# A change to a kernel

A Trainium2 kernel in raw Bass. Each change is traced through the code before it is run; then its result is given, and at the end why.

## The inputs

From the reference program:

~~~python
D_MODEL = 1024
BATCH = 1
SEQ = 512
DEPTH = 2
EPS = 1e-6
NEG_INF = -1e30
RET_HEADS = 4
RET_DK = 128
RET_DV = 128
RET_CHUNK = 128
RET_ROPE_BASE = 10000.0
SG_GROUPS = 4
SG_DIM = 128
SG_CHUNK = 128
DIL_PAIRS = ((128, 1), (512, 4), (2048, 16))
DIL_HEADS = 4
DIL_HD = 128
DIL_BLOCK = 128
N_DIL = 3
RET_KW = RET_HEADS * RET_DK
RET_W = RET_HEADS * RET_DV
SG_W = SG_GROUPS * SG_DIM
DIL_W = DIL_HEADS * DIL_HD
BRANCH_W = 512
N_BRANCH = 3
D_FF = ((8 * D_MODEL + 3 * 256 - 1) // (3 * 256)) * 256
IN_SPLITS = (RET_KW, RET_KW, RET_W, RET_W, SG_W, SG_W,
             N_DIL * DIL_W, N_DIL * DIL_W, N_DIL * DIL_W, N_BRANCH * D_MODEL)
N_IN = 10752
kernel_name = "hybrid_retention_gmlp_dilated_attention_trunk"
_drawn_inputs = setup_inputs
def setup_inputs(seed: int = 0) -> dict:
    key = jax.random.key(seed)
    ks = jax.random.split(key, 16)
    f32 = jnp.float32
    nrm = lambda k, shape: jax.random.normal(k, shape, f32)
    x = nrm(ks[0], (BATCH, SEQ, D_MODEL))
    g_mix = 1.0 + 0.02 * nrm(ks[1], (DEPTH, D_MODEL))
    w_in = nrm(ks[2], (DEPTH, D_MODEL, N_IN)) * D_MODEL ** -0.5
    ret_norm_g = 1.0 + 0.02 * nrm(ks[3], (DEPTH, RET_W))
    sg_ln_g = 1.0 + 0.02 * nrm(ks[4], (DEPTH, SG_W))
    sg_ln_b = 0.02 * nrm(ks[5], (DEPTH, SG_W))
    sg_w = nrm(ks[6], (DEPTH, SG_GROUPS, SG_CHUNK, SG_CHUNK)) * SG_CHUNK ** -0.5
    sg_b = 1.0 + 0.02 * nrm(ks[7], (DEPTH, SG_GROUPS, SG_CHUNK))
    dil_q_norm_g = 1.0 + 0.02 * nrm(ks[8], (DEPTH, DIL_HD))
    dil_k_norm_g = 1.0 + 0.02 * nrm(ks[9], (DEPTH, DIL_HD))
    w_branch = nrm(ks[10], (DEPTH, N_BRANCH, BRANCH_W, D_MODEL)) * BRANCH_W ** -0.5
    w_o = nrm(ks[11], (DEPTH, D_MODEL, D_MODEL)) * D_MODEL ** -0.5
    g_ffn = 1.0 + 0.02 * nrm(ks[12], (DEPTH, D_MODEL))
    w_gate_up = nrm(ks[13], (DEPTH, D_MODEL, 2 * D_FF)) * D_MODEL ** -0.5
    w_down = nrm(ks[14], (DEPTH, D_FF, D_MODEL)) * D_FF ** -0.5
    return {"x": x, "g_mix": g_mix, "w_in": w_in, "ret_norm_g": ret_norm_g,
            "sg_ln_g": sg_ln_g, "sg_ln_b": sg_ln_b, "sg_w": sg_w, "sg_b": sg_b,
            "dil_q_norm_g": dil_q_norm_g, "dil_k_norm_g": dil_k_norm_g,
            "w_branch": w_branch, "w_o": w_o, "g_ffn": g_ffn,
            "w_gate_up": w_gate_up, "w_down": w_down}
def setup_inputs(seed=0):
    import zlib
    import numpy as np
    out = dict(_drawn_inputs(seed))
    spreads = {}
    factors = {'ret_norm_g': 6.644,
     'sg_ln_g': 8.0,
     'sg_ln_b': 7.469,
     'sg_b': 5.884,
     'dil_q_norm_g': 8.0,
     'dil_k_norm_g': 8.0,
     'g_ffn': 2.948}
    for name, (base, spread) in spreads.items():
        noise = np.random.default_rng([zlib.crc32(name.encode()), seed]).standard_normal(out[name].shape)
        drawn = base * np.exp(spread * noise) if base else spread * noise
        out[name] = jnp.asarray(drawn.astype(out[name].dtype))
    for name, factor in factors.items():
        out[name] = (out[name] * factor).astype(out[name].dtype)
    return out
~~~

## The kernel

This version passes the check below. Parts that the changes do not touch are left out, as marked.

~~~python
from contextlib import ExitStack
import numpy as np
import concourse.bass as bass
from concourse import mybir
P = 128
D_MODEL = 1024
SEQ = 512
DEPTH = 2
EPS = 1e-6
HEADS = 4
N_GROUP = 3
D_FF = 2816
KT = D_MODEL // P
BLK = SEQ // P
# ... lines 15 to 23 left out
PART_SLOTS = 3
# ... lines 25 to 28 left out
F32R = mybir.dt.float32r
BF16 = mybir.dt.bfloat16
def tiles_of_layer():
# ... lines 32 to 38 stand in the diff
        out = []
        for n in range(0, KT, 2):
            out += [("gate", branch, n), ("gate", branch, n + 1), ("proj", branch, n), ("proj", branch, n + 1)]
# ... lines 42 to 55 left out
QUICK = (("a11", "b11"), ("s2", "t2"), ("a12", "b21"), ("s1", "t1"), ("s3", "t3"), ("s4", "b22"), ("a22", "t4"))
# ... lines 57 to 60 left out
TILES = tiles_of_layer()
AT = {t: i for i, t in enumerate(TILES)}
# ... lines 63 to 70 left out
BLOCKS, SLABS = blocks_of_tiles()
# ... lines 72 to 83 left out
SOURCE, _, B12_ROW, HOST_ROWS = sources()
FIRST_USE = {s: min(i for i, b in enumerate(BLOCKS) if any(x[0] == s for x in b)) for s in range(SLABS)}
LAST_BLOCK = {b[0]: (i, b) for i, bs in enumerate(BLOCKS) for b in bs}
PART_SLOT = [s % PART_SLOTS for s in range(SLABS - PART_SLOTS)] + list(range(PART_SLOTS))
SLOT_BEFORE = [next((u for u in range(s - 1, -1, -1) if PART_SLOT[u] == PART_SLOT[s]), SLABS - PART_SLOTS + s)
               for s in range(SLABS)]
SPLIT_AHEAD = 2
# ... lines 91 to 97 stand in the diff
assert all(d % PHASES == 0 and w >= SEQ for w, d in DILATIONS[1:])
SCORE_BLOCKS = [(0, b, kb) for b in range(BLK) for kb in range(max(b - 1, 0), b + 1)]
SCORE_BLOCKS += [(g, r, r) for g in range(1, N_GROUP) for r in range(PHASES)]
# ... lines 101 to 115 left out
def schedule():
    pre = {i: [] for i in range(len(TILES))}
    post = {i: [] for i in range(len(TILES))}
    for h in range(HEADS):
        t = AT["k", h, 0]
        for j in range(N_GROUP):
            post[t + j] += [("square", "ck", h, j), ("split_sq", "ck", h, j)]
            pre[t + ((2, 4, 4) if h > 0 else (3, 4, 4))[j]] += [("rowstat", "ck", h, j), ("rowstd", "ck", h, j)]
# ... lines 124 to 158 stand in the diff
        post[t + 5 + b] += [("ln", b)]
    for g in range(HEADS):
        post[AT["gate", 0, 2 + 2 * g] if g < 3 else AT["gate", 1, 0]] += [("mix", g), ("high", "ys", g), ("low", "ys", g)]
# ... lines 162 to 164 left out
            post[tile] += [("high", "h", which, n), ("low", "h", which, n), ("square", "n", which, n)]
# ... lines 166 to 187 left out
    steps, split = [], SPLIT_AHEAD
    for i in range(len(TILES)):
# ... lines 190 to 194 left out
        splits = []
# ... lines 196 to 212 left out
        elif i in AFTER_NORM:
            w = AFTER_NORM.index(i)
            steps += [("main", i, 0, KT)] + splits + later
            splits, later = [], []
            steps += [("main", i + 1, 0, STAT_AT), ("stat", "n", w), ("rstd", "n", w),
                      ("main", i + 1, STAT_AT, BCAST_AT), ("bcast", "n", w), ("keep_rstd", w),
# ... lines 219 to 225 stand in the diff
STAT_AT, BCAST_AT = 3, 6
AFTER_NORM = (AT["k", 0, 0], AT["fgate", 0, 0])
AHEAD_OF_NORM = 2
STEPS = schedule()
def keys(kind, *starts):
    return [s[1:] for s in STEPS if s[0] == kind and (not starts or s[1] in starts)]
class Signal:
    def __init__(self, sem, events, ahead=()):
        self.sem = sem
# ... lines 235 to 239 left out
    def at(self, base, *key):
        if "next" in key:
            key = key[1:] if key[0] == "next" else tuple(0 if k == "next" else k for k in key)
            return base + STRIDE + self.number[key]
        return base + self.number[key]
T_USERS = []
# ... lines 246 to 252 left out
SQ_KEYS = keys("square")
# ... lines 254 to 260 left out
def build(nc, x_in, weights, sums_dram, gain_first, vecs, spatial, rows, rotation, decay, masks, ident_in, pairs_dram, out):
    with ExitStack() as ctx:
        def sb(name, shape, dt=F32):
            return ctx.enter_context(nc.sbuf_tensor(name, shape, dt))
        def signal(name, events, ahead=()):
            return Signal(ctx.enter_context(nc.semaphore(name)), events, ahead)
# ... lines 267 to 270 left out
        h_high = sb("h_high", [P, KT, SEQ], F32R)
        h_low = sb("h_low", [P, KT, SEQ], F32R)
        def over(name, offset, shape, dt):
            return nc.alloc_sbuf_tensor_at(name, shape, dt, offset=offset)
        row_bytes = 4 * SEQ
        in_high_at = nc.sbuf_base
        in_high = sb("in_high", [P, 12, SEQ], F32R)
        in_low_at = nc.sbuf_base
# ... lines 279 to 284 stand in the diff
        s_low = over("s_low", work_at + 8 * row_bytes, [P, 4, 4, 2 * P], F32R)
        turned_at = nc.sbuf_base
        turned = sb("turned", [P, 4, SEQ])
        ret_v = turned[:, 3, :].rearrange("p (b e) -> p b e", b=BLK)
# ... lines 289 to 294 left out
        scaled = sb("scaled", [P, 2, SEQ])
        norm_rstd = sb("norm_rstd", [P, SEQ])
# ... lines 297 to 301 left out
        ones = sb("ones", [P, P])
# ... lines 303 to 306 left out
        eps_q = sb("eps_q", [P, 1])
        sqrt_out = sb("sqrt_out", [P, 1])
# ... lines 309 to 315 stand in the diff
        den = sb("den", [P, N_GROUP - 1, BLK])
        pairs = sb("pairs", [P, 2, 2, BLK, 2])
# ... lines 318 to 324 left out
        bn6 = sb("bn6", [P, BLK, 6])
        mv = sb("mv", [P, BLK, 2])
# ... lines 327 to 333 stand in the diff
        ret_q, ret_k, ret_y = work[:, 3, :], work[:, 4, :], work[:, 8, :]
        ret_g = [work[:, 5 + i, :] for i in range(2)]
        merged = [work[:, 9 + n, :] for n in range(KT)]
        gates = [work[:, 17 + n, :] for n in range(2)]
        sg_u = [work[:, n, :] for n in range(HEADS)]
        sg_v = work[:, 4:8, :]
        row_sq = [in_high[:, 8:10, :], in_low[:, 8:10, :]]
        ret_std, k_std2 = work[:, 16, :], work[:, 17, :]
        ssq = work[:, 12, :]
        RS_OFF = [m * SEQ - P * m * (m - 1) // 2 for m in range(BLK)]
# ... lines 344 to 350 stand in the diff
        part_high_w = signal("weight_high_ready", keys("split_high"), split_ahead)
        part_low_w = signal("weight_low_ready", keys("split_low"), split_ahead)
        tile_done = signal("slab_used_tile_done", PROJECTION_EVENTS)
        slab_used = Signal(tile_done.sem, PROJECTION_EVENTS)
# ... lines 355 to 357 left out
                    slab_used.number["slab", s] = tile_done.number[i,]
# ... lines 359 to 370 left out
        std_ready = signal("std_ready", keys("rstd"))
# ... lines 372 to 375 left out
        rstd_ready = signal("rstd_ready", keys("rstd"))
# ... lines 377 to 384 left out
        v_stored = signal("v_stored", keys("vtrans"))
# ... lines 386 to 392 left out
        probs_ready = signal("probs_ready", keys("weigh"))
        probs_turned = signal("probs_turned", keys("ptrans"))
        probsT_stored = signal("probsT_stored", keys("ptrans"))
# ... lines 396 to 402 stand in the diff
        ln_done = signal("ln_done", keys("ln"))
        weights_summed = ctx.enter_context(nc.semaphore("weights_summed"))
# ... lines 405 to 412 left out
        pairs_swapped = ctx.enter_context(nc.semaphore("pairs_swapped"))
        decay_loaded = ctx.enter_context(nc.semaphore("decay_loaded"))
# ... lines 415 to 420 stand in the diff
            return (dst.rearrange("p (r a t) -> p r a t", r=PHASES, a=2), src.rearrange("p (t r a) -> p r a t", r=PHASES, a=2),
                    other.rearrange("p (a t r) -> p r a t", r=PHASES, a=2))
        def in_order(dst, src, *others):
            return [halves(dst), parted(src)] + [halves(o) for o in others]
        def in_turn(stored):
            return stored.rearrange("p (a t) -> p t a", a=2)
# ... lines 427 to 446 left out
            return [part[:, ROW_KEYS.index(key) % 2, :] for part in row_sq]
        def std_place(key):
# ... lines 449 to 455 stand in the diff
            if u[0] == "vtrans":
                pe.wait_ge(v_stored.sem, v_stored.at(base, *u[1:]))
            elif u[0] == "ptrans":
                pe.wait_ge(probsT_stored.sem, probsT_stored.at(base, *u[1:]))
            elif u[0] == "rowstat":
                pe.wait_ge(rowstd_ready.sem, rowstd_ready.at(base, *u[1:]))
            else:
                pe.wait_ge(rstd_kept.sem, rstd_kept.at(base, u[2]))
# ... lines 464 to 504 left out
        kept_first, kept_s1t1, sum2, sum3 = sq[:, 0, :], sq[:, 1, :], scaled[:, 0, :], scaled[:, 1, :]
        first_gate = gates[0]
# ... lines 507 to 512 stand in the diff
                eng.wait_ge(bank_copied.sem, bank_copied.at(base, i))
            else:
                eng.wait_ge(tile_stored.sem, tile_stored.at(base, i))
# ... lines 516 to 522 left out
        def _(pool):
            started = [0]
            def sum_weights(dst, src, add):
                if add:
                    pool.dma_start(dst, src, accum_op=ALU.add, max_dma_last_dim=8 * P * 4).then_inc(weights_summed, 16)
                else:
                    pool.dma_start(dst, src).then_inc(weights_summed, 16)
                started[0] += 1
            for layer in range(DEPTH):
                pool.wait_ge(tile_stored.sem, tile_stored.at(layer * STRIDE, AT["rv", 0]))
# ... lines 533 to 575 left out
                    sp.wait_ge(score_taken.sem, score_taken.at(base, "rscore", h - 1, BLK - 1))
# ... lines 577 to 643 left out
        def _(pe):
            pe.wait_ge(consts_set, 4)
            def matmul(o, w, m, start, stop):
                return pe.matmul(o, w, m, start=start, stop=stop)
            seen_inputs = set()
            def quick(base, i, o):
                _, u, step = TILES[i]
                slot = PART_SLOT[BLOCKS[i][0][0]]
                high, low = input_parts(QUICK[step][0])
# ... lines 653 to 655 left out
                for k in range(4):
                    hi, lo = in_turn(high[:, k, :]), in_turn(low[:, k, :])
                    for c in range(2):
                        part = o[:, c * 2 * P:(c + 1) * 2 * P]
                        wh, wl = w_high[:, slot, 2 * k + c, :], w_low[:, slot, 2 * k + c, :]
                        onto = step in ONTO
                        pe.matmul(part, wh, hi, start=k + c == 0 and not onto, stop=False, skip_group_check=onto)
# ... lines 663 to 692 stand in the diff
                    return
                for n in range(first, end):
                    s, place, k = blocks[n]
# ... lines 696 to 701 left out
                    wh, wl = w_high[:, PART_SLOT[s], place, :], w_low[:, PART_SLOT[s], place, :]
                    matmul(o[:, :], wh, in_turn(hi), n == 0, False)
                    matmul(o[:, :], wh, in_turn(lo), False, False)
                    last = matmul(o[:, :], wl, in_turn(hi), False, n == len(blocks) - 1)
                    if n == len(blocks) - 1:
                        last.then_inc(tile_done.sem, 1)
                    elif LAST_BLOCK[s] == (i, (s, place, k)):
                        last.then_inc(slab_used.sem, 1)
            def stat(base, key):
                group = key[:2]
                if (key[0] == "n" or key[2] == 0) and STAT_GROUPS.index(group) > 0:
                    pe.wait_ge(std_ready.sem, std_ready.at(base, *STAT_GROUPS[STAT_GROUPS.index(group) - 1]))
                if key[0] == "n":
                    pe.wait_ge(summed.sem, summed.at(base, *key, KT - 1))
                    squares, col = ssq, 0
                else:
                    pe.wait_ge(squared.sem, squared.at(base, *key))
                    squares, col = sq[:, SQ_KEYS.index(key) % 2, :], BLK * key[2]
# ... lines 720 to 725 stand in the diff
                wait_turn_bank(pe, base, n)
                return turn_bank[n % 2]
# ... lines 728 to 732 left out
            for base in range(0, DEPTH * STRIDE, STRIDE):
                seen_inputs.clear()
                for kind, *key in STEPS:
# ... lines 736 to 755 left out
                    elif kind == "vtrans":
# ... lines 757 to 762 left out
                        last.then_inc(v_turned.sem, 1)
                    elif kind == "scores":
# ... lines 765 to 768 left out
                        for g, b, first, n in rows_of_unit(u):
                            at, k0 = (first - UNITS[u][0]) * P, SCORE_BLOCKS[first][2]
                            last = matmul(o[:, at:at + n * P], qk[g][:, b * P:(b + 1) * P],
                                          qk[3 + g][:, k0 * P:(k0 + n) * P], True, True)
                        last.then_inc(scored.sem, 1)
                    elif kind == "ptrans":
# ... lines 775 to 777 left out
                        for j, n in enumerate(UNITS[u]):
                            last = pe.transpose(o[:, j * P:(j + 1) * P], probs[:, n, :], ident[:, :])
                        last.then_inc(probs_turned.sem, 1)
                    elif kind == "pv":
# ... lines 782 to 794 stand in the diff
                        close(pe, base, [stat_done, rowstat_done, bcast_done, v_turned, scored, probs_turned, pv_done, ret_done])
                    elif kind == "rscore":
                        h, m = key
                        o = score_target(base, ("rscore", h, m))
                        pe.wait_ge(rotated.sem, rotated.at(base, "rk", h))
                        matmul(o[:, 0:SEQ - m * P], ret_k[:, m * P:(m + 1) * P], ret_q[:, m * P:SEQ],
                               True, True).then_inc(scored.sem, 1)
                    elif kind == "rpv":
                        h, = key
                        if h == 0:
                            pe.wait_ge(low_ready.sem, low_ready.at(base, "yc", HEADS - 1))
                        else:
                            pe.wait_ge(ret_copied.sem, ret_copied.at(base, h - 1))
                        pe.wait_ge(v_stored.sem, v_stored.at(base, "rv", h))
                        for m in range(BLK):
                            pe.wait_ge(score_taken.sem, score_taken.at(base, "rscore", h, m))
                            last = matmul(out_bank[:, m * P:SEQ], ret_v[:, m, :], ret_s[:, RS_OFF[m]:RS_OFF[m] + SEQ - m * P],
# ... lines 812 to 823 left out
        def _(act):
# ... lines 825 to 831 left out
                        act.wait_ge(slab_used.sem, slab_used.at(base, "slab", SLOT_BEFORE[s]))
# ... lines 833 to 850 left out
            for base in range(0, DEPTH * STRIDE, STRIDE):
                for kind, *key in STEPS:
# ... lines 853 to 863 left out
                    elif kind == "evac":
# ... lines 865 to 891 left out
                        if t[0] == "rg":
                            if t[1] > 1:
                                act.wait_ge(product.sem, product.at(base, "yr", t[1] - 2))
                            dst, func = ret_g[t[1] % 2], ACT.Silu
                        elif t[0] == "su":
                            dst, func = sg_u[t[1]], ACT.Gelu_apprx_tanh
                        else:
                            n = GATE_TILES.index(i)
                            dst, func = gates[n % 2], ACT.Sigmoid if t[0] == "gate" else ACT.Silu
                            if n >= 2:
                                u = TILES[GATE_TILES[n - 2]]
                                j = AT["proj" if u[0] == "gate" else "fup", u[1], u[2]]
# ... lines 904 to 914 stand in the diff
                            src = xT[:, key[2], :]
                        elif key[0] == "r":
# ... lines 917 to 928 left out
                    elif kind == "rowstd":
                        act.wait_ge(rowstat_done.sem, rowstat_done.at(base, *key))
                        if key[1] > 0:
                            if key[0] == "r":
                                act.wait_ge(product.sem, product.at(base, "yr", key[1] - 1))
                            else:
                                act.wait_ge(k_scaled.sem, k_scaled.at(base, "ck", key[1] - 1, key[2]))
                        act.activation(halves(std_place(key)),
                                       parted(turn_bank[T_USERS.index(("rowstat",) + key) % 2][:, :]), ACT.Sqrt, bias=eps[:, 0:1], scale=1.0 / P).then_inc(rowstd_ready.sem, 1)
                    elif kind == "rstd":
                        n = STAT_GROUPS.index(key)
# ... lines 940 to 946 stand in the diff
                                       scale=1.0 if key[0] == "cq" else 1.0 / width).then_inc(std_ready.sem, 1)
                    elif kind == "high":
# ... lines 949 to 953 left out
                        if key[0] == "yc":
                            act.wait_ge(pv_done.sem, pv_done.at(base, key[1], N_GROUP - 1))
# ... lines 956 to 959 left out
                        if key[0] in ("f1", "f2"):
                            act.activation(parts(key)[0], src.rearrange("p (a n) -> p a n", a=2), ACT.Copy).then_inc(
                                high_ready.sem, 1)
                            continue
                        dst = parts(key)[0]
                        if key[0] == "f":
                            act.activation(bank_order(dst), by_quarters(src), ACT.Copy).then_inc(high_ready.sem, 1)
                        else:
                            act.activation(halves(dst), parted(src), ACT.Copy).then_inc(high_ready.sem, 1)
                    elif kind == "part_high":
                        name, = key
                        if name in ("a12", "a22"):
                            act.wait_ge(tile_done.sem, tile_done.at(base, AT["fup", 0, 2 * PLAIN_PAIRS - 1]))
# ... lines 973 to 976 left out
                        act.activation(input_parts(name)[0], input_source(name), ACT.Copy).then_inc(
                            part_high.sem, 1)
# ... lines 979 to 989 stand in the diff
                        for u in ((0, 1), (2, 3))[step]:
                            for g, b, first, n in rows_of_unit(u):
                                p = probs[:, first:first + n, :]
# ... lines 993 to 998 left out
                    elif kind == "ptrans":
# ... lines 1000 to 1003 left out
                        act.activation(probsT[:, UNITS[u][0]:UNITS[u][0] + n, :], src, ACT.Copy).then_inc(
# ... lines 1005 to 1009 left out
                            act.wait_ge(product.sem, product.at(base, "yr", h - 1))
# ... lines 1011 to 1016 left out
        def _(dve):
# ... lines 1018 to 1040 left out
            for base in range(0, DEPTH * STRIDE, STRIDE):
# ... lines 1042 to 1056 left out
                for kind, *key in STEPS:
# ... lines 1058 to 1081 left out
                    elif kind == "evac":
# ... lines 1083 to 1088 left out
                        if t[0] == "quick":
# ... lines 1090 to 1093 left out
                            elif t[2] == S3T3:
                                dve.wait_ge(tile_stored.sem, tile_stored.at(base, first + S2T2))
                                dve.tensor_tensor(sum3, src, sum2, ALU.add).then_inc(tile_stored.sem, 1)
                                dve.wait_ge(bank_copied.sem, bank_copied.at(base, first + S1T1))
                                dve.wait_ge(tile_stored.sem, tile_stored.at(base, i))
                                chain(dve.tensor_tensor(kept_s1t1, kept_s1t1, sum3, ALU.subtract))
                            elif t[2] == S4B22:
# ... lines 1101 to 1103 left out
                                dve.wait_ge(bank_copied.sem, bank_copied.at(base, first + A12B21))
                                dst = product_slot(("f1", t[1]))
                                tmp_read.append((product, ("f1", t[1])))
                                dve.tensor_tensor(dst, first_gate, tmp[:, :], ALU.mult).then_inc(product.sem, 1)
# ... lines 1108 to 1110 left out
                        if t[0] in SCALED_ROLES:
                            n = SCALED_TILES.index(t)
                            if n >= 2:
# ... lines 1114 to 1124 stand in the diff
                            dve.tensor_tensor(*operands, ALU.mult).then_inc(tile_stored.sem, 1)
                        elif t[0] == "proj":
                            _, br, n = t
                            dve.wait_ge(activated.sem, activated.at(base, AT["gate", br, n]))
# ... lines 1129 to 1131 left out
                            else:
# ... lines 1133 to 1137 left out
                                else:
                                    dst = product_slot(("m", n))
# ... lines 1140 to 1196 left out
                    elif kind == "low":
# ... lines 1198 to 1203 left out
                        if key[0] in ("f1", "f2"):
                            dve.tensor_tensor(lo, src.rearrange("p (a n) -> p a n", a=2), hi, ALU.subtract).then_inc(
                                low_ready.sem, 1)
                            continue
                        if key[0] == "f":
                            dve.tensor_tensor(bank_order(lo), by_quarters(src), bank_order(hi), ALU.subtract).then_inc(
                                low_ready.sem, 1)
                            continue
                        dve.tensor_tensor(halves(lo), parted(src), halves(hi), ALU.subtract).then_inc(low_ready.sem, 1)
                    elif kind == "rstd":
                        dve.wait_ge(std_ready.sem, std_ready.at(base, *key))
                        if key[0] == "cq":
                            if key[1] > 0:
                                dve.wait_ge(exp_ready.sem, exp_ready.at(base, key[1] - 1, 1))
                            dve.reciprocal(crow[:, :, :].rearrange("p g b -> p (g b)"), std[:, :]).then_inc(
                                rstd_ready.sem, 1)
# ... lines 1220 to 1226 stand in the diff
                        dve.tensor_tensor(low, sq[:, SQ_KEYS.index(key) % 2, :], high, ALU.subtract).then_inc(
                            sq_split.sem, 1)
                    elif kind == "rowinv":
# ... lines 1230 to 1235 left out
                    elif kind == "rowscale":
                        h = key[1]
                        dve.wait_ge(activated.sem, activated.at(base, AT["rg", h]))
                        dst = product_slot(("yr", h))
# ... lines 1240 to 1243 left out
                        dve.tensor_tensor(dst, tmp[:, :], ret_g[h % 2], ALU.mult).then_inc(product.sem, 1)
# ... lines 1245 to 1248 left out
                        dve.wait_ge(scored.sem, scored.at(base, "scores", h, u))
# ... lines 1250 to 1260 left out
                        dve.wait_ge(score_taken.sem, score_taken.at(base, "scores", h, 2 * step + 1))
                        dve.wait_ge(rstd_ready.sem, rstd_ready.at(base, "cq", h))
# ... lines 1263 to 1273 left out
                    elif kind == "weigh":
# ... lines 1275 to 1289 left out
                        for g in range(1, N_GROUP):
                            at = SCORE_BLOCKS.index((g, 0, 0))
                            p = probs[:, at:at + PHASES, :]
                            last = dve.tensor_tensor(p, p, factor[:, 1, :].unsqueeze(2).broadcast_to([P, PHASES, P]),
                                                     ALU.mult)
                        last.then_inc(probs_ready.sem, 1)
                    elif kind == "rscore":
                        h, m = key
                        n = SEQ - m * P
                        dve.wait_ge(scored.sem, scored.at(base, "rscore", h, m))
# ... lines 1300 to 1303 left out
                    elif kind == "lnvar":
                        dve.wait_ge(spatial_loaded, base + 32)
# ... lines 1306 to 1312 stand in the diff
                        for b in range(BLK):
                            last = dve.bn_aggr(mv[:, b, :], bn6[:, b, :])
                        last.then_inc(ln_var.sem, 1)
# ... lines 1316 to 1325 left out
                    elif kind == "mix":
                        g, = key
                        dve.wait_ge(scored.sem, scored.at(base, "mix", g))
                        dve.wait_ge(activated.sem, activated.at(base, AT["su", g]))
                        dst = product_slot(("ys", g))
# ... lines 1331 to 1341 left out
    ka, va, ga, ub, vb = 512, 1024, 1536, 2048, 2560
    qc = 3072
    kc, vc, gates = qc + 1536, qc + 3072, qc + 4608
    def of(t):
        if t[0] in "qkv":
            return {"q": qc, "k": kc, "v": vc}[t[0]] + t[2] * 512 + t[1] * P
        if t[0] == "gate":
            return gates + t[1] * D_MODEL + t[2] * P
        return {"rq": 0, "rk": ka, "rv": va, "rg": ga, "su": ub, "sv": vb}[t[0]] + t[1] * P
    return of
def _weights(w_in, w_branch, w_o, w_gate_up, w_down):
    of = _columns()
    out = np.empty((DEPTH * HOST_ROWS + RAW_SLOTS, P, 8, P), np.float32)
    for layer in range(DEPTH):
        for t, blocks in zip(TILES, BLOCKS):
# ... lines 1357 to 1366 left out
            if t[0] == "proj":
                src, col, row0 = w_branch[layer, t[1]], t[2] * P, 0
            elif t[0] == "wo":
                src, col, row0 = w_o[layer], t[1] * P, 0
            elif t[0] in ("fgate", "fup"):
# ... lines 1372 to 1383 stand in the diff
            for s, place, k in blocks:
                r = row0 + k * P
                out[layer * HOST_ROWS + SOURCE[s], :, place, :] = src[r:r + P, col:col + P]
# ... lines 1387 to 1403 left out
    return rotation.astype(f), decay, masks, np.eye(P, dtype=f)
# ... lines 1405 to 1435 left out
~~~

## The check

Each version is built for the chip and then run in the instruction-level simulator with its race detector on. The run must end, and the outputs must be finite and agree with the reference within bounds. A version can fail by a data race, a semaphore race, a deadlock, NaN or inf, wrong values, a read of memory that it has not written, or a refusal by the build. The simulator fills memory that was never written with NaN and refuses most reads of bytes that still belong to an earlier tile.

## Change 1, to the kernel above

~~~diff
--- before.py
+++ after.py
@@ -32,7 +32,7 @@
     t = []
     for h in range(HEADS):
         t += [("k", h, g) for g in range(N_GROUP)] + [("q", h, g) for g in range(N_GROUP)]
-        t += [("v", h, g) for g in range(N_GROUP)]
+        t += [("va", h // 2, j) for j in range(4)] if h % 2 == 0 else [("vb", h // 2, j) for j in range(2)]
     for h in range(HEADS):
         t += [("rq", h), ("rk", h), ("rv", h), ("rg", h)]
     def gated(branch):
@@ -91,7 +91,8 @@
 PROJECTION_EVENTS = []
 for _i, _bs in enumerate(BLOCKS):
     PROJECTION_EVENTS += [("slab", b[0]) for b in _bs[:-1] if LAST_BLOCK[b[0]] == (_i, b)] + [(_i,)]
-SCALED_ROLES = {"rq", "rk", "v", "rv", "rg", "su", "gate", "fgate"}
+TOKEN_ROLES = {"va": 4, "vb": 2, "sv": 4}
+SCALED_ROLES = {"rq", "rk", "rv", "rg", "su", "gate", "fgate"}
 ACTIVATED_ROLES = {"rg", "su", "gate", "fgate"}
 PHASES = 4
 assert DILATIONS[0] == (P, 1) and SEQ == PHASES * P
@@ -124,35 +125,27 @@
             post[t + 3 + j] += [("rowinv", "ck", h, j), ("rowscale", "ck", h, j)]
             post[t + 3 + j] += [("square", "cq", h, j)]
             pre[t + 4 + j] += [("stat", "cq", h, j)]
-            if j > 0:
-                pre[t + 7 + j] += [("vtrans", "v", h, j)]
         pre[t + 6] += [("rstd", "cq", h)]
-        pre[t + 7] += [("scores", h, 0), ("scores", h, 1), ("expo", h, 0), ("vtrans", "v", h, 0)]
+        pre[t + 7] += [("scores", h, 0), ("scores", h, 1), ("expo", h, 0)]
         pre[t + 8] += [("scores", h, 2), ("scores", h, 3), ("expo", h, 1)]
         post[t + 8] += [("gather", h), ("swap", h)]
-        if h < HEADS - 1:
-            pre[t + 11] += [("weigh", h)]
-        if h < HEADS - 1:
-            pre[t + 12] += [("ptrans", h, 0), ("ptrans", h, 1)]
-        pre[t + 13] += [("ptrans", h, 2), ("pv", h, 0), ("ptrans", h, 3)]
-        pre[t + 14] += [("pv", h, 1), ("pv", h, 2), ("high", "yc", h), ("low", "yc", h)]
+        pre[t + 11] += [("weigh", h)]
+        pre[t + 12] += [("ptrans", h, 0), ("ptrans", h, 1)]
+        pre[t + 13] += [("ptrans", h, 2), ("ptrans", h, 3)]
+        at = t + (13 if h % 2 else 18)
+        pre[at] += [("pv", h, 0)]
+        pre[at + 1] += [("pv", h, 1), ("pv", h, 2), ("high", "yc", h), ("low", "yc", h)]
     for h in range(HEADS):
         t = AT["rq", h]
         post[t] += [("rotate", "rq", h)]
-        if h == 0:
-            pre[t + 2] += [("weigh", HEADS - 1)]
         post[t + 1] += [("rotate", "rk", h)]
-        pre[t + 3] += [("vtrans", "rv", h)]
-        if h == 0:
-            pre[t + 3] += [("ptrans", HEADS - 1, 0)]
-        pre[t + 3] += [("rscore", h, m) for m in range(2)]
-        if h == 0:
-            pre[t + 3] += [("ptrans", HEADS - 1, 1)]
+        pre[t + 3] += [("vtrans", "rv", h)] + [("rscore", h, m) for m in range(2)]
         pre[t + 4] += [("rscore", h, m) for m in range(2, BLK)]
-        pre[t + 6] += [("rpv", h), ("ocopy", h), ("square", "r", h), ("split_sq", "r", h)]
-        pre[t + 7] += [("rowstat", "r", h), ("rowstd", "r", h)]
-        post[t + 7] += [("rowinv", "r", h)]
-        post[t + 8] += [("rowscale", "r", h), ("high", "yr", h), ("low", "yr", h)]
+        last = t + (7 if h == 0 else 6)
+        pre[last] += [("rpv", h), ("ocopy", h), ("square", "r", h), ("split_sq", "r", h)]
+        pre[last + 1] += [("rowstat", "r", h), ("rowstd", "r", h)]
+        post[last + 1] += [("rowinv", "r", h)]
+        post[last + 2] += [("rowscale", "r", h), ("high", "yr", h), ("low", "yr", h)]
     t = AT["sv", 0]
     post[t + 4] += [("lnvar",)]
     for b in range(BLK):
@@ -219,7 +212,8 @@
                       ("main", i + 1, BCAST_AT, KT)]
         elif i - 1 not in AFTER_NORM[1:]:
             steps.append(("main", i, 0, len(BLOCKS[i])))
-        steps += splits + pre[i] + ([("evac", i)] if TILES[i][0] != "sv" else [("token_evac",)] if i == AT["sv", HEADS - 1] else [])
+        steps += splits + pre[i] + ([("evac", i)] if TILES[i][0] not in TOKEN_ROLES else
+                                [("token_evac", i)] if TILES[i][-1] == TOKEN_ROLES[TILES[i][0]] - 1 else [])
         steps += later + post[i]
     assert split == SLABS
     return steps
@@ -279,6 +273,8 @@
         in_low = sb("in_low", [P, 12, SEQ], F32R)
         normed = over("normed", in_high_at + 4 * row_bytes, [P, KT, SEQ], F32)
         input_sum = over("input_sum", in_low_at + 4 * row_bytes, [P, 2, 4, 2 * P], F32)
+        values_rows = [over("values_high", in_high_at + 10 * row_bytes, [P, 2, SEQ], F32),
+                       over("values_low", in_low_at + 10 * row_bytes, [P, 2, SEQ], F32)]
         work_at = nc.sbuf_base
         work = sb("work", [P, 19, SEQ])
         s_high = over("s_high", work_at, [P, 4, 4, 2 * P], F32R)
@@ -309,7 +305,7 @@
         gqk = sb("gqk", [P, 1])
         first_gain = sb("first_gain", [P, KT])
         std = sb("std", [P, N_GROUP * BLK])
-        rs = sb("rs", [P, BLK])
+        rs = sb("rs", [P, BLK + PHASES])
         crow = sb("crow", [P, N_GROUP, BLK])
         smax = sb("smax", [P, N_GROUP, BLK])
         smax2 = sb("smax2", [P, N_GROUP - 1, BLK])
@@ -327,7 +323,8 @@
         lnstd = sb("lnstd", [P, BLK])
         lnrs = sb("lnrs", [P, BLK])
         qk = [work[:, j, :] for j in range(6)]
-        v_tok = [work[:, 6 + g, :].rearrange("p (b e) -> p b e", b=BLK) for g in range(N_GROUP)]
+        va = [values_rows[r // 2][:, r % 2, :] for r in range(PHASES)]
+        vb = work[:, 6:8, :].rearrange("p a (b e) -> p (a b) e", b=2)
         probs = work[:, 9:13, :].rearrange("p a (n k) -> p (a n) k", k=P)
         probsT = work[:, 13:17, :].rearrange("p a (n k) -> p (a n) k", k=P)
         ret_s = work[:, 0:3, :].rearrange("p a n -> p (a n)")
@@ -344,7 +341,6 @@
         psum = [ctx.enter_context(nc.psum_tensor(f"bank{i}", [P, SEQ], F32)) for i in range(8)]
         main_bank, score_bank, turn_bank = psum[0:2], psum[2:4], psum[4:6]
         out_bank, stat_bank = psum[6], psum[7]
-        token_bank = score_bank + [out_bank, stat_bank]
         raw_loaded = [signal(f"raw_loaded{r}", [(s, i) for s in range(r, SLABS, RAW_SLOTS) for i in range(16)])
                       for r in range(RAW_SLOTS)]
         split_ahead = [(s,) for s in range(SPLIT_AHEAD)]
@@ -396,7 +392,7 @@
         pv_done = signal("pv_done", keys("pv"))
         ret_done = signal("ret_done", keys("rpv"))
         ret_copied = signal("ret_copied", keys("ocopy"))
-        values_ready = signal("spatial_values_ready", [(b,) for b in range(BLK)])
+        values_ready = signal("values_ready", [TILES[i][:-1] + (b,) for i, in keys("token_evac") for b in range(BLK)])
         ln_var = signal("ln_var_ready", [()])
         ln_std = signal("ln_std_ready", [()])
         sqrt_loaded = signal("sqrt_loaded", [(i,) for i in range(len(keys("load_sqrt")))])
@@ -415,6 +411,13 @@
         wait_carried = ctx.enter_context(nc.semaphore("wait_carried"))
         out_stored = ctx.enter_context(nc.semaphore("out_stored"))
         x_loaded = [ctx.enter_context(nc.semaphore(f"x_loaded{n}")) for n in range(KT)]
+        def token_bank(base, role, p, b):
+            if role == "sv":
+                return (score_bank + [out_bank, stat_bank])[b][:, :]
+            if role == "vb":
+                return turn_bank[b // 2][:, b % 2 * 2 * P:(b % 2 + 1) * 2 * P]
+            first = AT["va", p, 0]
+            return [bank_of(base, first), turn_bank[0], turn_bank[1], bank_of(base, first - 1)][b][:, :]
         def by_phase(dst, src, other, permuted):
             if not permuted:
                 return tuple(in_order(dst, src, other))
@@ -449,7 +452,12 @@
             if key[0] == "r":
                 return ret_std
             return prod[:, key[2], :] if key[2] < 2 else k_std2
+        place = {s: n for n, s in enumerate(STEPS)}
         def wait_turn_bank(pe, base, n):
+            for i, in keys("token_evac"):
+                behind = [m for m, u in enumerate(T_USERS) if place[u] > place["token_evac", i]][:2]
+                if TILES[i][0] != "sv" and n in behind:
+                    pe.wait_ge(values_ready.sem, values_ready.at(base, *TILES[i][:-1], BLK - 1))
             if n < 2:
                 return
             u = T_USERS[n - 2]
@@ -507,6 +515,8 @@
         def bank_of(base, i):
             if AHEAD_OF_NORM <= i < 2 * AHEAD_OF_NORM:
                 return score_bank[i - AHEAD_OF_NORM]
+            if TILES[i][0] == "k" and TILES[i][1] % 2 == 1 and TILES[i][2] == 0:
+                return stat_bank
             return main_bank[(base // STRIDE * len(TILES) + i) % 2]
         def wait_evacuated(eng, base, i):
             if (i,) in BY_SCALAR_KEYS:
@@ -663,30 +673,53 @@
                         pe.matmul(part, wh, lo, start=False, stop=False, skip_group_check=onto)
                         last = pe.matmul(part, wl, hi, start=False, stop=k == 3 and c == 1, skip_group_check=onto)
                 last.then_inc(tile_done.sem, 1)
-            def by_token(base, i, j):
-                if j == 0:
+            def by_token(base, i):
+                role, j = TILES[i][0], TILES[i][-1]
+                p = TILES[i][1] if role != "sv" else 0
+                if role == "sv" and j == 0:
                     pe.wait_ge(ret_copied.sem, ret_copied.at(base, HEADS - 1))
                     pe.wait_ge(std_ready.sem, std_ready.at(base, "cq", HEADS - 1))
+                if role != "sv" and j == 0:
+                    n = sum(place[u] < place["main", i, 0, KT] for u in T_USERS)
+                    wait_turn_bank(pe, base, n)
+                    wait_turn_bank(pe, base, n + 1)
+                if role == "va" and j == 0:
+                    wait_evacuated(pe, base, i - 2)
                 slab = BLOCKS[i][0][0]
                 pe.wait_ge(part_low_w.sem, part_low_w.at(base, slab))
-                for kk in range(2):
-                    k = 2 * j + kk
-                    wh, wl = (in_turn(w[:, PART_SLOT[slab], 4 * kk:4 * kk + 4, :].rearrange("p c n -> p (c n)"))
+                inner = KT // TOKEN_ROLES[role]
+                wide = 8 // inner
+                for kk in range(inner):
+                    k = inner * j + kk
+                    wh, wl = (in_turn(w[:, PART_SLOT[slab], wide * kk:wide * (kk + 1), :].rearrange("p c n -> p (c n)"))
                               for w in (w_high, w_low))
                     for b in range(BLK):
-                        hi, lo = (h[:, k, b * P:(b + 1) * P] for h in (h_high, h_low))
-                        o = token_bank[b][:, :]
-                        matmul(o, hi, wh, k == 0, False)
+                        if role == "va" and k == 0 and b == BLK - 1:
+                            wait_evacuated(pe, base, i - 1)
+                        hi, lo = (h[:, k, :].rearrange("p (i r) -> p r i", r=PHASES)[:, b, :] if role == "va" else
+                                  h[:, k, b * P:(b + 1) * P] for h in (h_high, h_low))
+                        o = token_bank(base, role, p, b)
+                        first, end = (b % 2 == 0, b % 2 == 1) if role == "vb" else (True, True)
+                        matmul(o, hi, wh, k == 0 and first, False)
                         matmul(o, hi, wl, False, False)
-                        last = matmul(o, lo, wh, False, k == KT - 1)
+                        last = matmul(o, lo, wh, False, k == KT - 1 and end)
                 last.then_inc(tile_done.sem, 1)
+            def wait_bank(base, i):
+                t = TILES[i]
+                if t[0] == "k" and t[1] % 2 == 1 and t[2] == 0:
+                    pe.wait_ge(std_ready.sem, std_ready.at(base, "cq", t[1] - 1))
+                elif t[0] == "k" and t[1] % 2 == 1:
+                    pe.wait_ge(values_ready.sem, values_ready.at(base, "va", t[1] // 2, {1: BLK - 1, 2: 0}[t[2]]))
+                else:
+                    same = [u for u in range(i) if TILES[u][0] not in TOKEN_ROLES and bank_of(base, u) is bank_of(base, i)]
+                    if same:
+                        wait_evacuated(pe, base, same[-1])
             def main(base, i, first, end):
-                if TILES[i][0] == "sv":
-                    by_token(base, i, TILES[i][1])
+                if TILES[i][0] in TOKEN_ROLES:
+                    by_token(base, i)
                     return
-                if i >= 2 * AHEAD_OF_NORM and first == 0:
-                    wait_evacuated(pe, base, i - (4 if i < 3 * AHEAD_OF_NORM else
-                                                  2 + HEADS if i in (AT["su", 0], AT["su", 1]) else 2))
+                if first == 0:
+                    wait_bank(base, i)
                 o, blocks = bank_of(base, i), BLOCKS[i]
                 if TILES[i][0] == "quick":
                     quick(base, i, o)
@@ -720,6 +753,10 @@
                 for b in range(BLK):
                     last = matmul(stat_bank[:, col + b:col + b + 1], squares[:, b * P:(b + 1) * P], ones[:, 0:1],
                                   True, True)
+                if key == ("n", 0):
+                    for r in range(PHASES):
+                        last = matmul(stat_bank[:, BLK + r:BLK + r + 1],
+                                      squares.rearrange("p (i r) -> p r i", r=PHASES)[:, r, :], ones[:, 0:1], True, True)
                 last.then_inc(stat_done.sem, 1)
             def turn(base, user):
                 n = T_USERS.index(user)
@@ -782,13 +819,15 @@
                         h, g = key
                         if g == 0 and h > 0:
                             pe.wait_ge(low_ready.sem, low_ready.at(base, "yc", h - 1))
-                        pe.wait_ge(v_stored.sem, v_stored.at(base, "v", h, g))
+                        pe.wait_ge(values_ready.sem, values_ready.at(base, "vb" if g == 0 else "va", h // 2, BLK - 1))
                         pe.wait_ge(probsT_stored.sem, probsT_stored.at(base, h, UNIT_OF_GROUP[g][-1]))
                         for n, (of, b, kb) in enumerate(SCORE_BLOCKS):
                             if of == g:
                                 o = (out_bank[:, b * P:(b + 1) * P] if g == 0 else
                                      out_bank[:, :].rearrange("p (i r) -> p r i", r=PHASES)[:, b, :])
-                                last = matmul(o, v_tok[g][:, kb, :], probsT[:, n, :],
+                                col = (h % 2 + 2 * max(g - 1, 0)) * P
+                                v = vb[:, kb, col:col + P] if g == 0 else va[kb][:, col:col + P]
+                                last = matmul(o, v, probsT[:, n, :],
                                               n == 0, n == len(SCORE_BLOCKS) - 1)
                         last.then_inc(pv_done.sem, 1)
                     elif kind == "fill_ahead":
@@ -904,11 +943,15 @@
                                 act.wait_ge(tile_stored.sem, tile_stored.at(base, j))
                         act.activation(dst, src, func).then_inc(activated.sem, 1)
                     elif kind == "token_evac":
-                        act.wait_ge(tile_done.sem, tile_done.at(base, AT["sv", HEADS - 1]))
+                        i, = key
+                        role, p = TILES[i][0], TILES[i][1] if TILES[i][0] != "sv" else 0
+                        act.wait_ge(tile_done.sem, tile_done.at(base, i))
                         act.wait_ge(rstd_ready.sem, rstd_ready.at(base, "n", 0))
                         for b in range(BLK):
-                            act.activation(sg_v[:, b, :], token_bank[b][:, :], ACT.Gelu_apprx_tanh,
-                                           scale=rs[:, b:b + 1]).then_inc(values_ready.sem, 1)
+                            dst, col = {"va": (va[b], BLK + b), "vb": (vb[:, b, :], b), "sv": (sg_v[:, b, :], b)}[role]
+                            act.activation(dst, token_bank(base, role, p, b),
+                                           ACT.Gelu_apprx_tanh if role == "sv" else ACT.Copy,
+                                           scale=rs[:, col:col + 1]).then_inc(values_ready.sem, 1)
                     elif kind == "square":
                         wait_square_read(act, base, key)
                         if key[0] == "n":
@@ -940,7 +983,7 @@
                         if n > 0:
                             act.wait_ge(rstd_ready.sem, rstd_ready.at(base, *STAT_GROUPS[n - 1]))
                         act.wait_ge(stat_done.sem, stat_done.at(base, *([k for k in keys("stat") if k[:2] == key][-1])))
-                        cols = N_GROUP * BLK if key[0] == "cq" else BLK
+                        cols = N_GROUP * BLK if key[0] == "cq" else BLK + PHASES if key == ("n", 0) else BLK
                         width = D_MODEL if key[0] == "n" else P
                         src = stat_bank[:, 0:cols]
                         act.activation(std[:, 0:cols], src, ACT.Sqrt, bias=(eps_q if key[0] == "cq" else eps)[:, 0:1],
@@ -979,11 +1022,7 @@
                     elif kind == "vtrans":
                         act.wait_ge(v_turned.sem, v_turned.at(base, *key))
                         src = turn_bank[T_USERS.index((kind,) + key) % 2][:, :].rearrange("p (b e) -> p b e", b=BLK)
-                        if key[0] == "v":
-                            dst = v_tok[key[2]]
-                        else:
-                            dst = ret_v[:, :, :]
-                        act.activation(dst, src, ACT.Copy).then_inc(v_stored.sem, 1)
+                        act.activation(ret_v[:, :, :], src, ACT.Copy).then_inc(v_stored.sem, 1)
                     elif kind == "expo":
                         h, step = key
                         act.wait_ge(max_ready.sem, max_ready.at(base, h, step))
@@ -1114,11 +1153,11 @@
                                 u = SCALED_TILES[n - 2]
                                 if u[0] in ("rq", "rk"):
                                     dve.wait_ge(rotated.sem, rotated.at(base, *u))
-                                elif u[0] in ("v", "rv"):
+                                elif u[0] == "rv":
                                     dve.wait_ge(v_turned.sem, v_turned.at(base, *u))
                                 else:
                                     dve.wait_ge(activated.sem, activated.at(base, AT[u]))
-                            operands = by_phase(scaled[:, n % 2, :], src, norm_rstd[:, :], t[0] == "v" and t[2] > 0)
+                            operands = by_phase(scaled[:, n % 2, :], src, norm_rstd[:, :], False)
                             dve.tensor_tensor(*operands, ALU.mult).then_inc(tile_stored.sem, 1)
                         elif t[0] in ("q", "k"):
                             operands = by_phase(qk[t[2] + (3 if t[0] == "k" else 0)], src, norm_rstd[:, :], t[2] > 0)
@@ -1220,7 +1259,8 @@
                         else:
                             if key[1] == 1:
                                 dve.wait_ge(bcast_done.sem, bcast_done.at(base, "n", 0))
-                            dve.reciprocal(rs[:, :], std[:, 0:BLK]).then_inc(rstd_ready.sem, 1)
+                            cols = BLK + PHASES if key[1] == 0 else BLK
+                            dve.reciprocal(rs[:, 0:cols], std[:, 0:cols]).then_inc(rstd_ready.sem, 1)
                     elif kind == "split_sq":
                         dve.wait_ge(sq_high_ready.sem, sq_high_ready.at(base, *key))
                         high, low = square_parts(key)
@@ -1306,7 +1346,7 @@
                         chain(dve.tensor_tensor(sgw[:, :, :], sgw[:, :, :],
                                                 mask[:, SPATIAL_MASK:SPATIAL_MASK + 1, :].broadcast_to([P, HEADS, P]), ALU.mult))
                         for b in range(BLK):
-                            dve.wait_ge(values_ready.sem, values_ready.at(base, b))
+                            dve.wait_ge(values_ready.sem, values_ready.at(base, "sv", b))
                             last = dve.bn_stats(bn6[:, b, :], sg_v[:, b, :])
                         chain(last)
                         own_wait(dve)
@@ -1372,12 +1412,16 @@
                 src, col, row0 = w_gate_up[layer], (D_FF if t[0] == "fup" else 0) + t[2] * P, 0
             elif t[0] == "down":
                 src, col, row0 = w_down[layer], t[2] * P, t[1] * FF_BLOCKS[0] * P
-            elif t[0] == "sv":
+            elif t[0] in TOKEN_ROLES:
+                names = {"sv": [("sv", c) for c in range(HEADS)],
+                         "va": [("v", 2 * t[1] + h, g) for g in (1, 2) for h in range(2)],
+                         "vb": [("v", 2 * t[1] + h, 0) for h in range(2)]}[t[0]]
                 for s, place, i in blocks:
-                    k, at = 2 * t[1] + i // 4, i % 4 * P
-                    values = w_in[layer][k * P:(k + 1) * P, of(("sv", 0)):of(("sv", 0)) + HEADS * P]
-                    values = values.reshape(P, 2 * P, 2).transpose(0, 2, 1).reshape(P, HEADS * P)
-                    out[layer * HOST_ROWS + SOURCE[s], :, place, :] = values[:, at:at + P]
+                    wide = len(names)
+                    k = 8 // wide * t[-1] + i // wide
+                    values = np.concatenate([w_in[layer][k * P:(k + 1) * P, of(n):of(n) + P] for n in names], axis=1)
+                    values = values.reshape(P, wide * P // 2, 2).transpose(0, 2, 1).reshape(P, wide * P)
+                    out[layer * HOST_ROWS + SOURCE[s], :, place, :] = values[:, i % wide * P:(i % wide + 1) * P]
                 continue
             else:
                 src, col, row0 = w_in[layer], of(t), 0
~~~

### Trace

1. The diff, hunk by hunk.
 - `tiles_of_layer`: the three `v` tiles per head become four `va` tiles (even heads) or two `vb` tiles (odd heads), per head pair.
 - Roles: `TOKEN_ROLES` is added and `v` leaves `SCALED_ROLES`.
 - `schedule`: `vtrans v` goes; `weigh`, `ptrans`, `pv`, `rpv` and `rowstat r` move; `token_evac` carries a tile index.
 - Buffers: `values_rows` lies over rows 10-11 of `in_high` and `in_low`; `rs` grows to 8 columns; `va` and `vb` replace `v_tok`.
 - PSUM: `token_bank` becomes a function over main, turn, score, out and stat banks; `bank_of` sends odd heads' `k` group 0 to `stat_bank`.
 - Semaphores: `values_ready` gets one event per token_evac and block.
 - `wait_turn_bank`: a loop of new waits on `values_ready`.
 - PE: `by_token` is generalised, `wait_bank` is new, `stat` gets four phase columns, `pv` reads `va`/`vb`.
 - ACT: `token_evac` writes three kinds of destination; `rstd` widens.
 - DVE: `v` branches go, the reciprocal widens, and the `lnvar` wait is renamed.
 - Host: `_weights` packs token roles generically.

2. Tile numbers. Head 0: `k` 0-2, `q` 3-5, `va` 6-9. Head 1 (t=10): `k` 10-12, `q` 13-15, `vb` 16-17. Head 2 starts at 18 with `va` at 24-27. Head 3 starts at 28 with `vb` at 34-35. `rq` 0 is tile 36. The pair still takes 18 tiles, so the total is unchanged.

3. Host packing. For `va`, `wide` is 4 and k = 2*t[-1] + i//4; for `vb`, `wide` is 2 and k = 4*t[-1] + i//2. In `by_token`, `inner` is 2 or 4 and `wide = 8 // inner` is 4 or 2. The two agree. The even/odd transpose is undone by `in_turn`. Column `(h % 2 + 2 * max(g - 1, 0)) * P` in `pv` matches the names order g outer, h inner.

4. Is the accumulation of `vb` sound, with two blocks in one bank? `first, end = (b % 2 == 0, b % 2 == 1)`: block 0 starts at k=0 and clears the bank's bits; block 1 comes without start onto clear bits and overwrites. The Trainium skill's PSUM page states exactly that: a start clears the whole bank's bits on those quadrants, and a later matmul without it overwrites where the bit is clear. Columns are disjoint, so this is sound.

5. Do the overlays collide? `va` occupies rows 10-11. `row_sq` already uses rows 8-9 during these heads and as late as the `r` statistics, after `yc` has been written, which points to these rows belonging to an input produced much later. The `parts` helper is left out, so the row of each key is not printed. Pair 1's `va` is written by ACT at tile 27; ACT's `high yc 1` at pre[24] waits `pv_done` of (1, 2), so the old values have been read. `vb` shares `work[6]` with `ret_g[1]`, which is written at tile 43; `high yc 3` at pre[42] comes first on ACT.

6. Main banks around `va`. Blocks 0 and 3 use the banks of tiles 6 and 5; `wait_evacuated(pe, base, i - 2)` and the wait on `i - 1` before block 3 cover tiles 4 and 5. Afterwards tile 10 goes to `stat_bank` behind `std_ready` of cq 0, tile 11 waits block 3, and tile 12 waits block 0. Parities 11/5 and 12/6 match.

7. Turn banks around `va`: what does `wait_turn_bank` do when `by_token` calls it? At tile 6, j=0, the PE executes `n = sum(place[u] < place["main", i, 0, KT] for u in T_USERS)` and then `wait_turn_bank(pe, base, n)` and `n + 1`. The construction of `T_USERS` is left out; the branches of `wait_turn_bank` name its kinds as vtrans, ptrans, rowstat and the norm broadcast. Before main 6 those are `bcast n 0` (main 2), and `rowstat ck 0` at pre[3], pre[4], pre[4]. So n = 4.

8. Inside, for the token_evac of tile 9: `behind = [m for m, u in enumerate(T_USERS) if place[u] > place["token_evac", i]][:2]`. Which turn users lie between main 6 and token_evac 9? The printed schedule puts at tiles 6-9 of head 0 only stat, rstd, scores, expo, gather and swap, plus splits. The `vtrans v` entries that used to sit there are removed, and the first `ptrans` is at pre[12], as is `rowstat ck 1`. No turn user is in between, as it must be while the turn banks are accumulating. Hence the first user after token_evac 9 has index 4, and `behind` = [4, 5].

9. `n in behind` is then true for n = 4 and again for n + 1 = 5, and the role is `va`, not `sv`. The PE issues `pe.wait_ge(values_ready.sem, values_ready.at(base, "va", 0, BLK - 1))`, which asks for the fourth event of that very token_evac. The loop stands ahead of `if n < 2: return`, and no test excludes a caller that is the token tile itself.

10. Who increments that semaphore? Only ACT in `token_evac`, after `act.wait_ge(tile_done.sem, tile_done.at(base, i))` with i = 9. The `tile_done` event of tile 9 is attached to the last matmul of `by_token(base, 9)`, later in the PE's own stream than the blocked wait at tile 6. In the first layer `values_ready` is 0 and has had no event before. PE waits for ACT, ACT waits for PE: a cycle.

11. Can an earlier increment satisfy it? `values_ready` lists events in token_evac order, and `va`, pair 0, is the first. Nothing else increments this signal in the printed lines. The same self-wait recurs for `vb` at tile 16: between main 16 and token_evac 17 only `scores` and `expo` of head 1 occur, so its own evac is again the one selected.

12. Remaining places, briefly. The phase statistics write `stat_bank` columns 4-7 for ("n", 0) only, and `std` has 12 columns, so 8 fit; `rs` 4-7 are written by the widened reciprocal before ACT's `rstd_ready` wait. The moved `scores 3` at pre[36] precede `rotate rq 0` at post[36], and DVE has already waited `scored` for them. `rpv 0` at pre[43] is listed before `vtrans rv 1`, so `ret_v` is read first.

13. Weighing. The arithmetic, bank handover and overlays hold as far as the printed lines show. The self-wait in steps 7 to 10 depends only on the order of steps, not on timing, and is met at tile 6 of the first layer. The forecast is a deadlock: the PE stands at the first `va` tile waiting for the evacuation of its own result. The one unseen support is the content of `T_USERS`, and the kinds named in `wait_turn_bank` leave no user in the gap.

Verdict before the run: it deadlocks (chance of passing: 4 in 100).

### Result

The version deadlocked.

~~~text
DeadlockException: Deadlock detected!
simulate(): machine quiescent with 8 timeline(s) still parked — deadlock:
  Core 0: ACT waits for PE, PE waits for ACT.
  Core 0: ACT is stuck at I-13108 (Activation, kernel.py:872): slab_used_tile_done (Sem105) is 6 and must be >= 7. PE I-1534 (Matmult, kernel.py:657) would add 1, but comes 26 instructions after I-1507, where PE is stuck; 433 more instructions would add to it.
  Core 0: PE is stuck at I-1507 (EventSemaphore, just before kernel.py:657): values_ready (Sem145) is 0 and must be >= 4. ACT I-13137 (Activation, kernel.py:952) would add 1, but comes 23 instructions after I-13108, where ACT is stuck; 41 more instructions would add to it.
  Core 0: PL is stuck at I-61 (DMACopy, kernel.py:539): tile_stored (Sem106) is 6 and must be >= 27. DVE I-15820 (TensorTensor, kernel.py:1164) would add 1, but comes 39 instructions after I-15779, where DVE is stuck; 315 more instructions would add to it.
  Core 0: DVE is stuck at I-15779 (Reciprocal, kernel.py:1257): std_ready (Sem118) is 1 and must be >= 2. ACT I-13111 (Activation, kernel.py:989) would add 1, but comes 2 instructions after I-13108, where ACT is stuck; 12 more instructions would add to it.
  Core 0: SP is stuck at I-354 (DMACopy, kernel.py:573): weight_low_ready (Sem104) is 9 and must be >= 10. DVE I-15781 (TensorTensor, kernel.py:1065) would add 1, but comes 1 instruction after I-15779, where DVE is stuck; 388 more instructions would add to it.
~~~

## Trying a fix

Steps 7 to 10 found this fault: PE I-1507 is the wait for `values_ready` 4 that `by_token` issues through `wait_turn_bank` at tile 6, with ACT's additions after tile 9. The token tile must wait for the two earlier turn users only; the new wait belongs to later users alone. Step 11's `vb` case shares the call.

~~~diff
--- before.py
+++ after.py
@@ -454,8 +454,8 @@
             return prod[:, key[2], :] if key[2] < 2 else k_std2
         place = {s: n for n, s in enumerate(STEPS)}
-        def wait_turn_bank(pe, base, n):
+        def wait_turn_bank(pe, base, n, by_tokens=False):
             for i, in keys("token_evac"):
                 behind = [m for m, u in enumerate(T_USERS) if place[u] > place["token_evac", i]][:2]
-                if TILES[i][0] != "sv" and n in behind:
+                if not by_tokens and TILES[i][0] != "sv" and n in behind:
                     pe.wait_ge(values_ready.sem, values_ready.at(base, *TILES[i][:-1], BLK - 1))
             if n < 2:
@@ -682,6 +682,6 @@
                 if role != "sv" and j == 0:
                     n = sum(place[u] < place["main", i, 0, KT] for u in T_USERS)
-                    wait_turn_bank(pe, base, n)
-                    wait_turn_bank(pe, base, n + 1)
+                    wait_turn_bank(pe, base, n, True)
+                    wait_turn_bank(pe, base, n + 1, True)
                 if role == "va" and j == 0:
                     wait_evacuated(pe, base, i - 2)
~~~

Token tiles now wait only for users n - 2 and n - 1, whose evacuations precede them, while the first transposes or statistics after each evacuation keep their wait on `values_ready`. At least two turn users lie between successive token groups, so no older evacuation is missed. The deadlock ends for `va` and `vb` alike. The risk is a second fault beyond tile 6, in the overlays, the scaled copies or left-out waits; a pass is more likely than not. Chance of passing: 72 in 100.

The patched version passed the check.

The run confirms that `by_token` may skip the new loop: both layers end, the race detector stays silent and the outputs agree, though the patched version was not run on a chip. The patch cures the fault. The waits on the two earlier turn users stay for token tiles, and later turn users still wait for `values_ready`. No overlap or part of the change is given up, and the printed code shows no other place to mend.

## Why change 1 failed

An in-order stream may not wait for an event that depends on its own later instruction. The rule follows from the code and the message. Before the change, each wait in `wait_turn_bank` was for the evacuation of an earlier turn user, which needed nothing that PE had still to issue. A chip would hang too: the Trainium skill's page on debugging hangs names unsatisfiable semaphore waits as a cause.

The trace in hindsight. Steps 8 to 10 decided it: the message confirms the wait for the fourth `values_ready` event and the cycle of PE and ACT, and agrees with `behind` = [4, 5].

Step 11 is false in "only `scores` and `expo` of head 1 occur": pre[16] also holds ("stat", "cq", 1, 2) and ("rstd", "cq", 1). Neither is a turn user by the printed branches, so its conclusion stands, though the failing version never reached tile 16.

Step 10 has ACT waiting for tile 9. That wait exists, but ACT stopped earlier, on `slab_used_tile_done`, which PE would raise behind its own wait. Its "Only ACT in `token_evac`" is too broad: the message counts 42 instructions that add to `values_ready`, and the `token_evac` steps of two layers make 40. The other two are not printed, and the cycle does not depend on them.

Step 7 rested on the left-out `T_USERS`; the message agrees with it without printing the index. Step 5's row use rested partly on the left-out `parts`. The failing version stopped before the overlays, the `vb` accumulation and the bank handover of steps 4 to 6. The patched version ran through them and passed, so the deadlock hid no second fault that this check finds.

To carry over. When a wait helper written for later users of a bank is also called by the tile that produces the awaited event, compute the helper's index for that caller and check that the event does not depend on instructions still behind the wait in the same stream.
